# A change to a kernel

A Trainium2 kernel in Tile. Each change is traced through the code before it is run; then its result is given, and at the end why.

## The inputs

From the reference program:

~~~python
D_MODEL = 1024
BATCH = 1
SEQ = 1024
DEPTH = 1
CHUNK = 64
D_MIX = D_MODEL
HEAD_DIM = 64
GROUP_W = D_MIX // 4
A_GROUPS = GROUP_W // HEAD_DIM
A_BLOCK = 128
B_HEADS = GROUP_W // HEAD_DIM
B_PREV_CHUNKS = 8
B_BAND = (B_PREV_CHUNKS + 1) * CHUNK
REL_CLIP = 128
C_HEADS = GROUP_W // HEAD_DIM
IDX_HEADS = 8
IDX_DIM = 64
TOPK_MAX = 256
Q_BLOCK = 128
T5_BUCKETS = 32
T5_MAX_DIST = 128
N_MEM = 256
M_HEADS = GROUP_W // HEAD_DIM
DEEPNORM_ALPHA = (2 * DEPTH) ** 0.25
DEEPNORM_BETA = (8 * DEPTH) ** -0.25
LN_EPS = 1e-5
SPLITS = (GROUP_W, GROUP_W, GROUP_W,
          GROUP_W, GROUP_W, GROUP_W, GROUP_W,
          GROUP_W, GROUP_W, GROUP_W, GROUP_W,
          IDX_HEADS * IDX_DIM, IDX_DIM, IDX_HEADS,
          GROUP_W, GROUP_W)
D_IN = sum(SPLITS)
kernel_name = "hybrid_streaming_gmlp_band_dsa_mem"
_first_inputs = setup_inputs
_narrow_inputs = setup_inputs
~~~

The reference program's inputs, by name, type and shape:

~~~text
x: float32 [1, 1024, 1024]
mem: float32 [1, 256, 1024]
ln_in_g: float32 [1024]
ln_in_b: float32 [1024]
w_in: float32 [1, 1024, 3912]
b_in: float32 [1, 3912]
a_ln_g: float32 [1, 256]
a_ln_b: float32 [1, 256]
a_ws: float32 [1, 4, 128, 128]
a_bs: float32 [1, 4, 128]
b_rel: float32 [1, 4, 257]
t5_table: float32 [32, 4]
w_mem_kv: float32 [1, 1024, 512]
w_out: float32 [1, 1024, 1024]
b_out: float32 [1, 1024]
ln_g: float32 [1, 1024]
ln_b: float32 [1, 1024]
~~~

## The kernel

This version passes the check below. Parts that the changes do not touch are left out, as marked.

~~~python
import math
from contextlib import ExitStack
import numpy as np
import concourse.bass as bass
import concourse.tile as tile
from concourse import mybir
from concourse.masks import make_identity
from concourse._compat import with_exitstack
F32 = mybir.dt.float32
F32R = mybir.dt.float32r
F16 = mybir.dt.float16
BF16 = mybir.dt.bfloat16
U16 = mybir.dt.uint16
F8 = mybir.dt.int8
U32 = mybir.dt.uint32
AF = mybir.ActivationFunctionType
ALU = mybir.AluOpType
AX = mybir.AxisListType
PSUM = bass.MemoryType.PSUM
DRAM = bass.MemoryType.DRAM
P = 128
NB = 8
KT = 8
SEQ = 1024
DM = 1024
EPS = 1e-5
ALPHA = 2.0 ** 0.25
NEG = -1e30
LOW = -2e38
PSHIFT = 14.0 * math.log(2.0)
TOPK = 256
C0_FIRST, LATE = (0, 1, 6, 7, 5), "17 16 15 14 04 13 03 12 02 11 10"
HR = 2
WH = (0, 0)
MHB = 2
LAG_O = 14
OB, LB = 400, 0
LG_AT = 0
PRELOAD = (6,)
FIRST_LOADS = "xgmxmwxwx"
ML_V = (6,)
HR_V = 6
LB_V = (7, 6)
HR_S4 = 3
WO_V = 2
LAG, LAG_T, LAG_S, LAG_C = 22, 15, 4, 6
INDEX_ORDER, EARLY = "h0 q2 h1 q3 h2 h3", "a0 a1 m0 m1"
B0_ORDER, B1_ORDER, C0_PROJ = "g0 v1 g1 k0 k1", "q0 q1 k0 k1 v0 g0 v1 g1", "k0 k1 q0 q1 v0 g0 v1 g1"
RATES = (48, 64, 64, 64)
PRI = 10 ** 6
PACE = ((10,), (7,), (7,), (10,), (15,))
MASKS = (6, 7, 5), (4, 3, 2)
C1_STEPS = 40
C1_ORDER, C1_HELD, HELD_PARTS, HELD_STEPS = "k0 k1 v1 q1 v0 g1", "q0 g0", 5, 16
OUT_FROM, OUT_PER = 3, 1
S4, EV, WB, SB, BOOST = 8, 4, 5, 4, 400
TB = 4
INDEX_GROUPS = (2, 3), (4,), (5,), (6,), (7,)
BANKS = {"pp": 2, "qk": 2, "pt": 3, "pv": 1}
A_U, A_V, A_G, B_Q, B_K, B_V, B_G = 0, 256, 512, 768, 1024, 1280, 1536
C_Q, C_K, C_V, C_G, I_Q, I_K, I_W, M_Q, M_G = 1792, 2048, 2304, 2560, 2816, 3328, 3392, 3400, 3656
def f32(ap):
    return ap.bitcast(F32)
@with_exitstack
def tile_trunk(ctx, tc, x, mem, ln_in_g, ln_in_b, w_in, b_in, a_ln_g, a_ln_b, a_ws, a_bs,
               b_rel_rev, t5_table, w_mem, w_out, b_out, ln_g, ln_b, bucket1h, out):
    nc = tc.nc
    G, SP = nc.gpsimd, nc.sync
    class Engine:
        def __init__(self, engine):
            self.engine, self.after, self.last = engine, None, None
        def __getattr__(self, name):
            op = getattr(self.engine, name)
            def run(*a, **k):
                ins = op(*a, **k)
                self.last = ins.ins
                if self.after is not None:
                    tc.add_manual_dep(ins.ins, self.after.name, mybir.DependencyInfo(
                        mybir.DependencyClass.NoSync, mybir.DependencyReason.DATA), reason="filler")
                return ins
            return run
    PE, V, S = Engine(nc.tensor), Engine(nc.vector), Engine(nc.scalar)
    def run(steps):
        while True:
            try:
                next(steps)
            except StopIteration as e:
                return e.value
    cp = ctx.enter_context(tc.tile_pool(name="cp", bufs=1))
    gp = ctx.enter_context(tc.tile_pool(name="gp", bufs=1))
    ps = ctx.enter_context(tc.tile_pool(name="ps", bufs=1, space=PSUM))
    dp = ctx.enter_context(tc.tile_pool(name="dp", bufs=1, space=DRAM))
    ident = cp.tile([P, P], F32, name="ident")
    make_identity(nc, ident)
    mhalf = cp.tile([P, 1], F32, name="mhalf")
    V.memset(mhalf, -0.5)
    shift1 = cp.tile([P, 1], F32, name="shift1")
    V.memset(shift1, PSHIFT)
    one = cp.tile([P, 1], BF16, name="one")
    S.activation(one, mhalf, AF.Copy, scale=-2.0)
    def bcast(t, vec):
        n = vec.shape[-1]
        SP.dma_start(out=t, in_=bass.AP(tensor=vec.tensor, offset=vec.offset, ap=[[0, P], [1, n]]))
    def rstd_of(var, tmp):
        G.tensor_scalar(tmp, var, EPS, 0.0, ALU.add, ALU.add)
        G.tensor_tensor(tmp, tmp, mhalf, ALU.pow)
    col = {}
    bias = cp.tile([P, 31], F32, name="bias")
    hbias = cp.tile([P, 31], F32, name="hbias")
    spans = ((0, 26, P), (I_K, 1, 72), (M_Q, 4, P))
    for c0, n, _ in spans:
        for t in range(n):
            col[c0 + t * P] = len(col)
    def load_biases():
        V.memset(hbias, 0.0)
        for c0, n, m in spans:
            a = col[c0]
            SP.dma_start(out=bias[:m, a:a + n], in_=b_in[c0:c0 + n * m].rearrange("(t p) -> p t", p=m))
            V.tensor_scalar(hbias[:m, a:a + n], bias[:m, a:a + n], 0.5, None, ALU.mult)
    h_dram = [dp.tile([P, DM], F32, name=f"h_dram{r}") for r in range(NB)]
    gate_dram = [[dp.tile([P, 512], F32, name=f"gate{k}_{i}") for i in range(2)] for k in range(KT)]
    mix_dram = [dp.tile([P, KT, P], F32, name=f"mix{r}") for r in range(NB)]
    rows_dram = {g: dp.tile([4, 384], F32, name=f"rows_dram{g}") for g in "BC"}
    near_dram = {g: dp.tile([P, 4, 384], F32, name=f"near_dram{g}") for g in "BC"}
    hT = [[gp.tile([P, KT, 512], F32R, tag="big", bufs=4, name=f"hT{part}{i}") for part in "hl"] for i in range(2)]
    def hh(k, a, b):
        return hT[a // 512][0][:, k, a % 512:a % 512 + b - a]
    def hl(k, a, b):
        return hT[a // 512][1][:, k, a % 512:a % 512 + b - a]
    def s4(name, dt=F32R, shape=(P, SEQ)):
        return gp.tile(list(shape), dt, tag="s4", bufs=S4, name=name)
    def small(shape, name, bufs=3):
        return gp.tile(list(shape), F32, tag=name, bufs=bufs, name=name)
    def lane(base):
        was = tc.cur_priority
        tc.cur_priority = base
        return was
    ep = ctx.enter_context(ExitStack())
    E = ep.enter_context(tc.tile_pool(name="ep", bufs=1))
    def ev(name, bufs=EV):
        return E.tile([P, 512], F32, tag="ev", bufs=bufs, name=name)
    def bank(tag, name=None):
        return ps.tile([P, 512], F32, tag=tag, bufs=BANKS[tag], name=name or tag)
    loads = []
    def wblock(w, c0, m=P):
        raw = E.tile([P, KT, P], F32, tag="raw", bufs=2, name="raw")
        loads.append(SP.dma_start(out=raw[:, :, :m], in_=w[:, c0:c0 + m].rearrange("(k p) c -> p k c", p=P)).ins)
        ts = []
        if m < P:
            narrow = [gp.tile([P, 2, KT // 2, m], F32R, tag=tag, bufs=1, name="wnar") for tag in ("planes", "score6")]
        for q in range(2):
            t = E.tile([P, 2, 4, P], F32R, tag="w", bufs=WB, name="wblk") if m == P else narrow[q]
            r = raw[:, 4 * q:4 * q + 4, :m]
            if WH[0] <= len(loads) < WH[1]:
                G.tensor_scalar(t[:, 0], r, 1.0, 0.0, ALU.mult, ALU.add)
            else:
                S.activation(t[:, 0], r, AF.Copy)
            G.tensor_sub(t[:, 1], r, f32(t[:, 0]))
            ts.append(t)
        return ts
    def project(t, a, b, m=P, hi=hh, lo=hl, tag="pp"):
        acc = bank(tag, "acc")
        for k in range(KT):
            wh, wl = t[k // 4][:, 0, k % 4, :m], t[k // 4][:, 1, k % 4, :m]
            PE.matmul(acc[:m, :b - a], wh, hi(k, a, b), start=(k == 0), stop=False)
            PE.matmul(acc[:m, :b - a], wh, lo(k, a, b), start=False, stop=False)
            PE.matmul(acc[:m, :b - a], wl, hi(k, a, b), start=False, stop=(k == KT - 1))
            yield
        return acc
    HALVES = ((0, 512), (512, 1024))
    def silu_of(acc, bcol):
        hb = hbias[:, bcol:bcol + 1]
        xh, t = ev("xh"), ev("t")
        S.activation(xh, acc, AF.Identity, bias=hb, scale=0.5)
        S.activation(t, acc, AF.Tanh, bias=hb, scale=0.5)
        V.scalar_tensor_tensor(t, t, 1.0, xh, ALU.add, ALU.mult)
        return t
    def gelu_of(acc, bcol):
        xh, t = ev("xh"), ev("t")
        S.activation(xh, acc, AF.Identity, bias=hbias[:, bcol:bcol + 1], scale=0.5)
        S.activation(t, xh, AF.Square)
        G.tensor_scalar(t, t, 4 * 0.044715, 1.0, ALU.mult, ALU.add)
        G.tensor_mul(t, t, xh)
        S.activation(t, t, AF.Tanh, scale=2.0 * math.sqrt(2.0 / math.pi))
        V.scalar_tensor_tensor(t, t, 1.0, xh, ALU.add, ALU.mult)
        return t
    def v_parts(vT, dst, nblk, tag="pp"):
        pt = bank(tag, "vt")
        for j in range(nblk):
            PE.transpose(pt[:, j * P:(j + 1) * P], vT[:, j * P:(j + 1) * P], ident)
        src = pt[:, :nblk * P].rearrange("p (r h d) -> p r h d", r=nblk, h=2)
        res = ev("vr")
        rest = res[:, :nblk * P].rearrange("p (r h d) -> p r h d", r=nblk, h=2)
        S.activation(dst[:, :, :, 0, :], src, AF.Copy)
        V.tensor_sub(rest, src, dst[:, :, :, 0, :])
        V.tensor_copy(dst[:, :, :, 1, :], rest)
        G.tensor_sub(dst[:, :, :, 2, :], rest, dst[:, :, :, 1, :])
    def two_heads(q, k, pieces):
        last = None
        for accs, c, n, qs, ks in pieces:
            for t, (x, y) in enumerate(((q[0], k[0]), (q[1], k[0]), (q[0], k[1]))):
                for odd in range(2):
                    rows = slice(64 * odd, 64 * odd + 64)
                    ins = PE.matmul(accs[odd][:, c:c + n], x[rows, qs:qs + P], y[rows, ks:ks + n],
                                    start=(t == 0), stop=(t == 2))
                    if last is not None:
                        tc.add_manual_dep(ins.ins, last.name, mybir.DependencyInfo(
                            mybir.DependencyClass.NoSync, mybir.DependencyReason.DATA), reason="in turn")
                    last = ins.ins
    def two_banks():
        return bank("qk"), bank("pt", "qk")
    def pieces_of(n):
        return {640: ((0, 384), (384, 640)), 768: ((0, 384), (384, 768)), 896: ((0, 384), (384, 896)),
                1024: ((0, 512), (512, 1024))}.get(n, ((0, n),))
    g_in = s4("g_in", F32)
    b_col = cp.tile([P, KT], F32, name="b_col")
    mT = [s4(f"mT{i}", F32R, (P, 4, 256)) for i in range(4)]
    def x_load(rb):
        tag = ("S", "S", "S", "S", "s4", "score7", "v3", "v3")[rb]
        xt = gp.tile([P, DM], F32, tag=tag, bufs={"S": SB, "v3": 2, "s4": S4}.get(tag, 1), name="xt")
        SP.dma_start(out=xt, in_=x[rb * P:(rb + 1) * P, :])
        return xt
    def x_rows(rb, xt):
        st = E.tile([P, 2, 6], F32, tag="st", bufs=2, name="st")
        V.bn_stats(st[:, 0], xt[:, :512])
        V.bn_stats(st[:, 1], xt[:, 512:])
        mv = E.tile([P, 2], F32, tag="mv", bufs=2, name="mv")
        V.bn_aggr(mv, st)
        rs = E.tile([P, 1], F32, tag="rs", bufs=2, name="rs")
        with tc.high_priority(offset=BOOST):
            rstd_of(mv[:, 1:2], rs)
        V.scalar_tensor_tensor(xt, xt, mv[:, 0:1], g_in, ALU.subtract, ALU.mult)
        with tc.high_priority(offset=BOOST):
            S.activation(xt, xt, AF.Copy, scale=rs)
    def x_parts(half, xts):
        high, rest = hT[half]
        for k in range(KT):
            pt = bank(("pt", "qk")[k % 2], "xT")
            for j in range(4):
                PE.transpose(pt[:, j * P:(j + 1) * P], xts[j][:, k * P:(k + 1) * P], ident)
            begin = S.activation(high[:, k, :], pt, AF.Identity, bias=b_col[:, k:k + 1])
            end = V.scalar_tensor_tensor(rest[:, k, :], pt, b_col[:, k:k + 1], f32(high[:, k, :]), ALU.add, ALU.subtract)
        return end.ins, begin.ins
    def mem_load(r):
        mt = s4("mt", F32)
        SP.dma_start(out=mt, in_=mem[r * P:(r + 1) * P, :])
        return mt
    def mem_parts(r, mt):
        for q in range(2):
            pt = bank("pt")
            for j in range(4):
                k = 4 * q + j
                PE.transpose(pt[:, j * P:(j + 1) * P], mt[:, k * P:(k + 1) * P], ident)
            src, dst = pt.rearrange("p (a b) -> p a b", a=4), slice(r * P, (r + 1) * P)
            S.activation(mT[q][:, :, dst], src, AF.Copy)
            V.tensor_sub(mT[2 + q][:, :, dst], src, f32(mT[q][:, :, dst]))
    def mhi(k, a, b):
        return mT[k // 4][:, k % 4, a:b]
    def mlo(k, a, b):
        return mT[2 + k // 4][:, k % 4, a:b]
    def gate_half(t, c0, kt, i, tag="pp"):
        acc = yield from project(t, *HALVES[i], tag=tag)
        with tc.high_priority(offset=BOOST):
            g = silu_of(acc, col[c0])
        SP.dma_start(out=gate_dram[kt][i], in_=g)
    def parts_half(t, c0, parts, a, b):
        hi, lo = parts
        acc = yield from project(t, a, b)
        n, bc = b - a, bias[:, col[c0]:col[c0] + 1]
        with tc.high_priority(offset=BOOST):
            S.activation(hi[:, a:b], acc[:, :n], AF.Identity, bias=bc)
            V.scalar_tensor_tensor(lo[:, a:b], acc[:, :n], bc, f32(hi[:, a:b]), ALU.add, ALU.subtract)
    farB = cp.tile([P, 384], BF16, name="farB")
    V.memset(farB, 0.0)
    V.memset(farB[64:128, 0:64], NEG)
    xts, mts, w_kv = [], [], []
    for what in FIRST_LOADS:
        if what == "x":
            xts.append(x_load(len(xts)))
        if what == "m":
            mts.append(mem_load(len(mts)))
        if what == "w":
            w_kv.append(wblock(w_mem, len(w_kv) * P))
        if what == "g":
            bcast(g_in, ln_in_g)
    SP.dma_start(out=b_col, in_=ln_in_b.rearrange("(t p) -> p t", p=P))
    load_biases()
    for r in range(2):
        mem_parts(r, mts[r])
    for rb in range(4):
        x_rows(rb, xts[rb])
    def kv_of_mem(i):
        t = ev("kv")
        for pair in range(2):
            acc = run(project(w_kv[2 * i + pair], 0, 256, P, mhi, mlo))
            S.activation(t[:, pair * 256:pair * 256 + 256], acc[:, :256], AF.Copy)
            if not i:
                w_kv.append(wblock(w_mem, 256 + pair * P))
        return t
    km = kv_of_mem(0)
# ... lines 301 to 307 left out
    def ik_half(a, b):
        acc = run(project(wik, a, b, 72))
        bk = col[I_K]
        with tc.high_priority(offset=BOOST):
            for lo in (0, 64):
                S.activation(ikh[lo:lo + 64, a:b], acc[0:64, :], AF.Identity, bias=bias[0:64, bk:bk + 1])
            S.activation(iwT[64:72, a:b], acc[64:72, :], AF.Identity, bias=bias[64:72, bk:bk + 1])
            for lo in (0, 64):
                V.scalar_tensor_tensor(ikl[lo:lo + 64, a:b], acc[0:64, :], bias[0:64, bk:bk + 1],
                                       f32(ikh[0:64, a:b]), ALU.add, ALU.subtract)
    with tc.issue_after(loads[3]):
        xts += [x_load(rb) for rb in range(4, NB)]
    ik_half(0, 512)
    with tc.issue_after(first_half[0]):
        for rb in range(4, NB):
            x_rows(rb, xts[rb])
    run(gate_half(wmg, M_G, 6, 0, "pv"))
    second_half = x_parts(1, xts[4:])
    v3m_t = s4("v3m", BF16, (P, 2048))
# ... lines 327 to 329 left out
    ik_half(512, 1024)
    run(gate_half(wmg, M_G, 6, 1, "pv"))
    iw = cp.tile([P, NB, 8], F32, name="iw")
    km_t = s4("km", F32R, (P, 2, 2, 256))
    kmem = [(km_t[:, 0, i, :], km_t[:, 1, i, :]) for i in range(2)]
    with tc.issue_after(second_half[0]), tc.issue_after(second_half[1]):
        S.activation(km_t[:, 0], km.rearrange("p (i n) -> p i n", i=2), AF.Copy)
        V.tensor_sub(km_t[:, 1], km.rearrange("p (i n) -> p i n", i=2), f32(km_t[:, 0]))
    def near_table(g, t):
        SP.dma_start(out=rows_dram[g], in_=t)
        SP.dma_start(out=near_dram[g], in_=rows_dram[g].unsqueeze(0).to_broadcast([P, 4, 384]))
    def table_loads():
        rev, oh = ev("rev")[:4, :257], ev("oh")[:32, :384]
        tab = E.tile([32, 4], F32, name="tab")
        SP.dma_start(out=rev, in_=b_rel_rev)
        SP.dma_start(out=oh, in_=bucket1h)
        SP.dma_start(out=tab, in_=t5_table)
        return rev, oh, tab
    def tables(rev, oh, tab):
        nbt = ev("nbt")[:4, :384]
        V.memset(nbt, 0.0)
        V.tensor_scalar(nbt[:, 127:383], rev[:, 0:256], rev[:, 0:1], 8.0, ALU.subtract, ALU.mult)
        near_table("B", nbt)
        ptc = bank("pv", "oh")
        PE.matmul(ptc[:4, :384], tab, oh, start=True, stop=True)
        nct = ev("nct")[:4, :384]
        V.tensor_copy(nct, ptc[:4, :384])
        near_table("C", nct)
    RBS = list(range(2, NB))
    score = {rb: gp.tile([P, (rb + 1) * P], F32, name=f"score{rb}", tag=f"score{rb}") for rb in RBS}
    def iq_tile(j):
        t = wblock(w_in, I_Q + j * P)
        q = [s4("iqh"), s4("iql")]
        for a, b in ((256, 512), (512, 1024)):
            run(parts_half(t, I_Q + j * P, q, a, b))
        return q
    def index_heads(j, q):
        for rbs in INDEX_GROUPS:
            rs = {rb: [gp.tile([P, 1024], F32, tag="S", bufs=SB, name="relu") for _ in range(2)] for rb in rbs}
            pieces = [(rb, a, b, two_banks()) for rb in rbs for a, b in pieces_of((rb + 1) * P)]
            two_heads(q, (ikh, ikl), [(accs, 0, b - a, rb * P, a) for rb, a, b, accs in pieces])
            for rb, a, b, accs in pieces:
                for odd in range(2):
                    S.activation(rs[rb][odd][:, a:b], accs[odd][:, :b - a], AF.Relu, scale=0.125)
            for rb in rbs:
                n = (rb + 1) * P
                for odd in range(2):
                    h = 2 * j + odd
                    r = rs[rb][odd]
                    if h == 0:
                        V.tensor_scalar(score[rb], r[:, :n], iw[:, rb, h:h + 1], None, ALU.mult)
                    else:
                        V.scalar_tensor_tensor(score[rb], r[:, :n], iw[:, rb, h:h + 1], score[rb], ALU.mult, ALU.add)
    def gelu_half(t, c0, i):
        acc = yield from project(t, *HALVES[i])
        with tc.high_priority(offset=BOOST):
            return gelu_of(acc, col[c0])
    def gate_of_a(p):
        wu, wg = wblock(w_in, A_U + p * P), wblock(w_in, A_G + p * P)
        for i in range(2):
            u = yield from gelu_half(wu, A_U + p * P, i)
            acc = yield from project(wg, *HALVES[i], tag="pv")
            with tc.high_priority(offset=BOOST):
                g = silu_of(acc, col[A_G + p * P])
                G.tensor_mul(u, u, g)
            SP.dma_start(out=gate_dram[p][i], in_=u)
    table_parts = table_loads()
    iqs = [iq_tile(0)]
    with tc.issue_after(loads[-1]):
        for rb in range(NB):
            SP.dma_start(out=h_dram[rb], in_=xts[rb])
    tables(*table_parts)
    iqs.append(iq_tile(1))
    ptw = bank("pv", "iwt")
    for rb in range(NB):
        PE.transpose(ptw[:, rb * 8:rb * 8 + 8], iwT[64:72, rb * P:(rb + 1) * P], ident[64:72, 64:72])
    S.activation(iw, ptw[:, :64].rearrange("p (a b) -> p a b", a=NB), AF.Copy, scale=8.0 ** -0.5)
    wg7 = []
    def gates_of(order):
        for what, j in order.split():
            if what == "a":
                yield from gate_of_a(int(j))
            if what == "m":
                wg7.append(wg7[0] if wg7 else wblock(w_in, M_G + P))
                yield from gate_half(wg7[0], M_G + P, 7, int(j))
    for what, j in INDEX_ORDER.split():
        j = int(j)
        if what == "q":
            iqs.append(iq_tile(j))
        if what == "h":
            index_heads(j, iqs[j])
        run(gates_of(f"{what}{j}"))
        if what == "h" and j == 3:
            for rb in RBS:
                V.memset(score[rb][0:64, (rb + 1) * P - 64:(rb + 1) * P], LOW)
    def spread(pt, n):
        t = gp.tile([P, 10, P], F16, tag="pT", bufs=TB, name="pT")
        ph, pl = [t[:, a:a + 4].rearrange("p j q -> p (j q)") for a in (0, 4)]
        S.activation(ph[:, :n], pt[:, :n], AF.Copy)
        V.tensor_sub(pl[:, :n], pt[:, :n], ph[:, :n])
        return [ph[:, j * P:(j + 1) * P] for j in range(n // P)], [pl[:, j * P:(j + 1) * P] for j in range(n // P)]
    def turned(sc, n):
        row, nb = sc.bitcast(F16), n // P
        both = 4 * n <= 2048
        high, rest = row[:, 2 * n:3 * n], row[:, 3 * n:4 * n] if both else row[:, :n]
        G.tensor_scalar(high, sc[:, :n], 1.0, 0.0, ALU.mult, ALU.add)
        G.tensor_sub(rest, sc[:, :n], high)
        t = gp.tile([P, 10, P], F16, tag="pT", bufs=TB, name="pT")
        if both:
            SP.dma_start_transpose(out=t[:, :2 * nb, :], in_=row[:, 2 * n:4 * n])
        else:
            SP.dma_start_transpose(out=t[:, :nb, :], in_=high)
            SP.dma_start_transpose(out=t[:, nb:2 * nb, :], in_=rest)
        return [t[:, j] for j in range(nb)], [t[:, nb + j] for j in range(nb)]
    def pv_mm(pv, j, ph, pl, v3, first, last):
        PE.matmul(pv[:, j * 192:j * 192 + 192], ph, v3.rearrange("p t d -> p (t d)"),
                  start=first, stop=False)
        PE.matmul(pv[:, j * 192:j * 192 + 128], pl, v3[:, 0:2].rearrange("p t d -> p (t d)"),
                  start=False, stop=last)
    done = []
    def normalized(pv, rsum, kt):
        ri = small([P, 2], "ri")
        V.reciprocal(ri, rsum)
        o = small([P, 2, 64], "o", 2)
        done.append(V.tensor_reduce(o, pv[:, :384].rearrange("p (h t d) -> p h d t", h=2, t=3), AX.X, ALU.add).ins)
        for odd in range(2):
            S.activation(o[:, odd], o[:, odd], AF.Copy, scale=ri[:, odd:odd + 1])
        return o
    def gated(o, gate, dst):
        pt = bank("pt")
        PE.transpose(pt[:, :P], o.rearrange("p h d -> p (h d)"), ident)
        V.tensor_mul(dst, pt[:, :P], gate)
    def gate_of(kt, rb):
        t = gp.tile([P, P], F32, tag="gate", bufs=2, name="gate")
        SP.dma_start(out=t, in_=gate_dram[kt][rb // 4][:, (rb % 4) * P:(rb % 4 + 1) * P])
        return t
    def store_mix(kt, rb, t):
        SP.dma_start(out=mix_dram[rb][:, kt, :], in_=t)
    class Item:
        def __init__(self, scores, turn, values, close=None):
            self.scores, self.turn, self.values, self.close = scores, turn, values, close
    def parts_of(items):
        n = len(items)
        parts = []
        for t in range(n + 3):
            now, prev, prev2, prev3 = [items[t - d] if 0 <= t - d < n else None for d in range(4)]
            if now:
                parts.append(now.scores)
            if prev2:
                parts.append(prev2.values[-1])
            if prev:
                parts.append(prev.turn[0])
            if prev3 and prev3.close:
                parts.append(prev3.close)
            if prev:
                for turn, values in zip(prev.turn[1:], prev.values):
                    parts += [turn, values]
        return parts
    def parts_behind(items, d):
        n = len(items)
        parts = []
        for t in range(n + d + 1):
            now, then, past = [items[t - e] if 0 <= t - e < n else None for e in (0, d, d + 1)]
            if now:
                parts.append(now.scores)
            if then:
                parts.append(then.values[0])
            if past:
                parts.append(past.close)
            if then:
                parts += then.values[1:]
        return parts
    marks = []
    class Filler:
        def __init__(self, steps, engines, lag, priority=None):
            self.steps, self.engines, self.lag, self.owed, self.left = steps, engines, lag, 0.0, True
            self.priority = priority
        def take(self, n):
            self.owed += n
            while self.left and self.owed >= 1:
# ... lines 510 to 513 left out
                if self.priority is not None:
                    was = lane(self.priority)
                self.left = next(self.steps, run) is not run
                if self.priority is not None:
                    self.priority = lane(was)
                for e in self.engines:
                    e.after = None
        def finish(self):
            while self.left:
                self.take(1)
    def mark():
        marks.append({e: e.last for e in (PE, V, S)})
    def weave(parts, steps=None, n=0, pacing=(), lag=LAG):
        fillers = [(Filler(steps, (PE,), lag), n)] if steps else []
        for part in parts:
            part()
            mark()
            for f, n in (*fillers, *pacing):
                f.take(n / len(parts))
        for f, _ in fillers:
            f.finish()
    def mix_of_m(pair, rbs, q):
        d = {}
        def scores():
# ... lines 538 to 540 left out
            for odd in range(2):
                V.tensor_reduce(nb[:, odd], accs[odd].rearrange("p (r n) -> p r n", r=2), AX.X, ALU.max)
            S.activation(nb, nb, AF.Identity, bias=shift1, scale=-0.125)
            for r in range(2):
                d["rsum", r] = small([P, 2], "rsum", 5)
                sc = gp.tile([P, 1024], F32, tag="S", bufs=SB, name="sc")
                for odd in range(2):
                    S.activation(sc[:, odd * 256:odd * 256 + 256], accs[odd][:, 256 * r:256 * r + 256], AF.Exp,
                                 bias=nb[:, odd, r:r + 1], scale=0.125, accum_out=d["rsum", r][:, odd:odd + 1])
                d["p", r] = turned(sc, 512)
        def values(r):
            ph, pl = d["p", r]
            pv = bank(("pv", "pt")[r], "pv")
            for odd in range(2):
                for i in range(2):
                    pv_mm(pv, odd, ph[2 * odd + i], pl[2 * odd + i], v3m[pair][:, i, odd], i == 0, i == 1)
            d["o", r] = normalized(pv, d["rsum", r], 6)
        def close():
            for r, rb in enumerate(rbs):
                t = small([P, P], "mix", 2)
                gated(d["o", r], gate_of(6 + pair, rb), t)
                store_mix(6 + pair, rb, t)
        return Item(scores, [], [lambda: values(0), lambda: values(1)], close)
    def mix_of(kt, rb, kb0, st, near, far_of, last):
        by_dma = kt < 4
        q, k, v3 = st
        nk = rb + 1 - kb0
        n = nk * P
# ... lines 569 to 571 left out
        def scores():
            d["rsum"] = small([P, 2], "rsum", 5)
            d["sc"] = [gp.tile([P, 1024], F32, tag="S", bufs=SB, name="sc") for _ in range(2)]
# ... lines 575 to 590 left out
            nb = small([P, 2], "nb")
            S.activation(nb, mx[:, :, nmx[0] - 1], AF.Identity, bias=shift1, scale=-1.0)
            for odd in range(2):
                sc = d["sc"][odd]
# ... lines 595 to 597 left out
        def turn(odd, c):
            sc = d["sc"][odd]
            m = min(4, nk - c)
            pt = bank("pt")
            for j in range(m):
                PE.transpose(pt[:, j * P:(j + 1) * P], sc[:, (c + j) * P:(c + j + 1) * P], ident)
            d["p", odd, c] = spread(pt, m * P)
        def values(odd, c):
            if not odd and not c:
                d["pv"] = bank(("pv", "pt")[rb % 2 and by_dma], "pv")
            ph, pl = [part[c:] for part in d["p", odd]] if by_dma else d["p", odd, c]
            for j in range(min(4, nk - c)):
                pv_mm(d["pv"], odd, ph[j], pl[j], v3[:, kb0 + c + j, odd], c + j == 0, c + j == nk - 1)
            if odd and c == chunks[-1]:
                d["o"] = normalized(d["pv"], d["rsum"], kt)
        def close():
            last(lambda dst: gated(d["o"], gate_of(kt, rb), dst))
        steps = [(odd, c) for odd in range(2) for c in chunks]
        return [Item(scores, [] if by_dma else [lambda s=s: turn(*s) for s in steps], [lambda s=s: values(*s) for s in steps], close)]
    def queries_of_m(pair, q):
        wmq = wblock(w_in, M_Q + pair * P)
        q += [s4("mqh"), s4("mql")]
        for a, b in HALVES:
            yield from parts_half(wmq, M_Q + pair * P, q, a, b)
    def attention_of_m(pair, q):
        return parts_behind([mix_of_m(pair, (rb, rb + 1), q) for rb in range(0, NB, 2)], 1)
# ... lines 624 to 640 left out
    def a_norm(nat, vt):
        st = E.tile([P, 6], F32, tag="st", bufs=2, name="st")
        V.bn_stats(st, nat)
        mv = E.tile([P, 2], F32, tag="mv", bufs=2, name="mv")
        V.bn_aggr(mv, st)
        rs = E.tile([P, 1], F32, tag="rs", bufs=2, name="rs")
        rstd_of(mv[:, 1:2], rs)
        V.scalar_tensor_tensor(vt, nat, mv[:, 0:1], alg, ALU.subtract, ALU.mult)
        V.scalar_tensor_tensor(vt, vt, rs, alb, ALU.mult, ALU.add)
    def a_rows(ga):
        nat = s4("nat", F32)
        for r2 in range(2):
            pt = bank("pt", "avt")
            for r in range(2):
                for p in range(2):
                    c = (2 * r2 + r) * P
                    PE.transpose(pt[:, r * 256 + p * P:r * 256 + p * P + P], ga[p][:, c:c + P], ident)
            S.activation(nat[:, r2 * 512:r2 * 512 + 512], pt, AF.Copy)
        return nat
    gates_a = {}
    def a_norms(nat, r2):
        vts = gp.tile([P, 2, 256], F32, tag="vt", bufs=1, name="vt")
        for r in range(2):
            a_norm(nat[:, (2 * r2 + r) * 256:(2 * r2 + r + 1) * 256], vts[:, r])
        return vts
    def a_mix(vts, i, r2):
        if i not in gates_a:
            gates_a[i] = [gp.tile([P, 512], F32, tag="near", bufs=2, name="gate_a") for _ in range(2)]
# ... lines 669 to 682 left out
    def near_bias(g, pair):
        t = gp.tile([P, 2, 256], F32, tag="near", bufs=2, name=f"near{g}")
        d = near_dram[g]
        SP.dma_start(out=t, in_=bass.AP(tensor=d.tensor, offset=d.offset + 768 * pair + P - 1,
                                        ap=[[4 * 384 - 1, P], [384, 2], [1, 256]]))
        G.memset(t[0:64, :, 192:256], NEG)
        return t
    class Pair:
        def __init__(self, cq, ck, cv, cg, kt, pair, bank="pt"):
            self.c = [c + pair * P for c in (cq, ck, cv, cg)]
            self.kt, self.bank = kt + pair, bank
            self.w, self.turned = {}, []
        def weight(self, what):
            if what not in self.w:
                self.w[what] = wblock(w_in, self.c["qkvg".index(what)])
            return self.w[what]
        def piece(self, what, half):
            w, c = self.weight(what), self.c["qkvg".index(what)]
            if what == "q":
                if not hasattr(self, "q"):
                    self.q = [s4("qh"), s4("ql")]
                yield from parts_half(w, c, self.q, *HALVES[half])
            if what == "k":
                if not hasattr(self, "k"):
                    self.k = [s4("kh"), s4("kl")]
                yield from parts_half(w, c, self.k, *HALVES[half])
            if what == "g":
                yield from gate_half(w, c, self.kt, half)
            self.turn()
            if what == "v":
                if not hasattr(self, "v3"):
                    self.v3 = gp.tile([P, NB, 2, 3, 64], BF16, tag="v3", bufs=2, name="v3")
                acc = yield from project(w, *HALVES[half])
                with tc.high_priority(offset=BOOST):
                    vT = ev("vT")
                    S.activation(vT, acc, AF.Identity, bias=bias[:, col[c]:col[c] + 1])
                self.turned.append((vT, half))
        def turn(self):
            while self.turned:
                vT, half = self.turned.pop()
                v_parts(vT, self.v3[:, 4 * half:4 * half + 4], 4, self.bank)
        def all(self, order="q0 q1 v0 g0 v1 g1 k0 k1"):
            order = order.split()
            for i, (what, half) in enumerate(order):
                steps = self.piece(what, int(half))
                yield next(steps)
                if order[i + 1:] and order[i + 1][0] == "g":
                    self.weight("g")
                yield from steps
            self.turn()
        def stacks(self):
            return self.q, self.k, self.v3
    B = [Pair(B_Q, B_K, B_V, B_G, 2, p) for p in range(2)]
    C = [Pair(C_Q, C_K, C_V, C_G, 4, p, ("pt", "pp")[p]) for p in range(2)]
    mq = [[], []]
    ga = {}
    def gating_of_a(i, p):
        if not p:
            ga[i] = [None, None, [wblock(w_in, A_V), wblock(w_in, A_V + P)]]
        ga[i][p] = yield from gelu_half(ga[i][2][p], A_V + p * P, i)
    def first_filler():
        yield from gating_of_a(0, 0)
        yield from gating_of_a(0, 1)
        yield from queries_of_m(1, mq[1])
        nat = a_rows(ga[0])
        vts = a_norms(nat, 0)
        yield from gating_of_a(1, 0)
        steps = gating_of_a(1, 1)
        yield from some(steps, KT // 2)
        a_mix(vts, 0, 0)
        late.append(a_norms(nat, 1))
        yield from steps
    def some(steps, n):
        for _ in range(n):
            yield next(steps)
    late = []
    def second_filler():
        steps = B[0].piece("q", 0)
# ... lines 761 to 769 left out
        steps = B[0].all(B0_ORDER)
# ... lines 771 to 776 left out
    def junk():
        return gp.tile([P, 1024], BF16, tag="jk", bufs=1, name="jk")
    NR = len(RBS)
    NV = 3
    cnt = cp.tile([P, NR], F32, name="cnt")
    sgn = cp.tile([P, NR], F32, name="sgn")
    need = cp.tile([P, NR], F32, name="need")
    nn = cp.tile([P, NR], F32, name="nn")
    n511 = cp.tile([P, NR], F32, name="n511")
    nkey = cp.tile([P, NR], F32, name="nkey")
# ... lines 787 to 791 left out
    def search():
        thr = cp.tile([P, NR], U32, name="thr")
        cand = cp.tile([P, NR], U32, name="cand")
        bit = cp.tile([P, NR], U32, name="bit")
        c = cp.tile([P, NR], F32, name="c")
        v, s = slice(0, NV), slice(NV, NR)
        hi = cp.tile([P, NV], U32, name="hi")
        lo = cp.tile([P, NV], F32, name="lo")
        plane, low = [], []
        c0 = 0
        for i in range(NV):
            n = (RBS[i] + 1) * P
            plane.append(planes[:, c0:c0 + n])
            c0 += n
            V.tensor_copy(plane[-1], score[RBS[i]].bitcast(BF16).rearrange("p (n t) -> p n t", t=2)[:, :, 1])
            low.append(score[RBS[i]].bitcast(U16).rearrange("p (n t) -> p n t", t=2)[:, :, 0])
        V.memset(thr, 0)
        V.tensor_scalar(thr[:, s], thr[:, s], 1 << 31, None, ALU.bitwise_or)
        def counts_s():
            for i in range(NV, NR):
                n = (RBS[i] + 1) * P
                S.activation(E.tile([P, 1024], F8, tag="jka", bufs=1, name="jka")[:, :n], score[RBS[i]], AF.Sign,
                             bias=f32(cand[:, i:i + 1]), accum_out=c[:, i:i + 1])
        def settle(b):
            V.tensor_tensor(bit, c, bar, ALU.is_ge)
            V.scalar_tensor_tensor(thr, bit, b, thr, ALU.logical_shift_left, ALU.bitwise_or)
        for b in range(30, 15, -1):
            V.tensor_scalar(cand, thr, 1 << b, None, ALU.bitwise_or)
            counts_s()
            for i, y in enumerate(plane):
                V.tensor_scalar(junk()[:, :y.shape[-1]], y, f32(cand[:, i:i + 1]), None, ALU.is_ge, ALU.add,
                                accum_out=c[:, i:i + 1])
            settle(b)
            yield
        V.tensor_copy(hi, thr[:, v])
        V.tensor_scalar(cand[:, v], hi, 16, None, ALU.logical_shift_right)
        V.tensor_copy(lo, cand[:, v])
        for i, y in enumerate(plane):
            n = y.shape[-1]
            V.tensor_scalar(junk()[:, :n], y, f32(hi[:, i:i + 1]), None, ALU.is_gt, ALU.add, accum_out=c[:, i:i + 1])
            same = junk().bitcast(U16)[:, :n]
            V.tensor_scalar(same, y.bitcast(U16), lo[:, i:i + 1], None, ALU.is_equal)
            V.tensor_tensor(y.bitcast(U16), same, low[i], ALU.mult)
            yield
        V.tensor_sub(bar[:, v], bar[:, v], c[:, v])
        V.memset(thr[:, v], 0)
        for b in range(15, -1, -1):
            V.tensor_scalar(cand, thr, 1 << b, None, ALU.bitwise_or)
            counts_s()
            V.tensor_copy(lo, cand[:, v])
            for i, y in enumerate(plane):
                V.tensor_scalar(junk()[:, :y.shape[-1]], y.bitcast(U16), lo[:, i:i + 1], None, ALU.is_ge, ALU.add,
                                accum_out=c[:, i:i + 1])
            settle(b)
            yield
        V.tensor_tensor(thr[:, v], thr[:, v], hi, ALU.bitwise_or)
        t, u, d = f32(thr[:, s]), f32(cand[:, s]), c[:, s]
        V.tensor_scalar(t, t, -1.0, None, ALU.mult)
        V.tensor_scalar(d, t, 2.0 ** -126, None, ALU.is_ge)
        V.tensor_mul(t, t, d)
        V.scalar_tensor_tensor(u, t, 1.25 * 2.0 ** -24, t, ALU.mult, ALU.add)
        for i in range(NV, NR):
# ... lines 854 to 861 left out
    planes = gp.tile([P, max(2048, sum((rb + 1) * P for rb in RBS[:NV]))], BF16, tag="planes", bufs=1, name="planes")
# ... lines 863 to 869 left out
    bar = cp.tile([P, NR], F32, name="bar")
    V.tensor_copy(bar[:, :NV], need[:, :NV])
    V.scalar_tensor_tensor(bar[:, NV:], need[:, NV:], 2.0, nkey[:, NV:], ALU.mult, ALU.subtract)
    for i, rb in enumerate(RBS):
        S.activation(score[rb], score[rb], AF.Copy, scale=sgn[:, i:i + 1])
    vth = cp.tile([P, NR], F32, name="vth")
    left = cp.tile([P, NR], F32, name="left")
    def masks(rbs):
        for rb in rbs:
            i, n = RBS.index(rb), (rb + 1) * P
            v = vth[:, i:i + 1]
            S.activation(score[rb], score[rb], AF.Copy, scale=sgn[:, i:i + 1])
            V.tensor_scalar(junk()[:, :n], score[rb], v, None, ALU.is_gt, ALU.add, accum_out=left[:, i:i + 1])
            V.tensor_scalar(left[:, i:i + 1], left[:, i:i + 1], -1.0, float(TOPK), ALU.mult, ALU.add)
# ... lines 884 to 887 left out
            pr = planes[:, (i % 2) * 1024:(i % 2) * 1024 + 1024].bitcast(F16)
            V.tensor_tensor_scan(pr[:, :n], one.to_broadcast([P, n]), eq[:, :n], 0.0, ALU.mult, ALU.add)
            yield
            V.scalar_tensor_tensor(eq[:, :n], pr[:, :n], left[:, i:i + 1], eq[:, :n], ALU.is_gt, ALU.mult)
            yield
            V.scalar_tensor_tensor(score[rb], score[rb], v, eq[:, :n], ALU.is_lt, ALU.add)
            S.activation(score[rb], score[rb], AF.Copy, scale=NEG)
            yield
    def search_and_masks():
        yield from search()
        yield from masks(MASKS[0])
    topk = [Filler(search_and_masks(), (V, S), LAG_S, PRI)]
    def pace(i):
        return [(f, n) for f, n in zip(topk, PACE[i])]
    def early_steps():
        yield from gates_of(EARLY)
        yield from queries_of_m(0, mq[0])
    steps = early_steps()
    count = 2 * KT + sum({"a": 4, "m": 1}[what] * KT for what, _ in EARLY.split())
    weave([lambda: next(steps)] * count, None, 0, pace(0))
    run(steps)
    weave(attention_of_m(0, mq[0]), first_filler(), RATES[0], pace(1), LAG_T)
    weave(attention_of_m(1, mq[1]), second_filler(), RATES[1], pace(2), LAG_T)
    nearB = [near_bias("B", pair) for pair in range(2)]
    def mixes_of_b(pair):
        items = []
        for rb in range(NB):
            kb0 = max(0, rb - 4)
            nfar = max(0, (rb + 1 - kb0) * P - 256)
            def last(write, rb=rb):
                t = small([P, P], "mix", 2)
                write(t)
                store_mix(2 + pair, rb, t)
            items += mix_of(2 + pair, rb, kb0, B[pair].stacks(), lambda odd: nearB[pair][:, odd, :],
                            lambda lo, hi, nfar=nfar: farB[:, 384 - nfar + lo:384 - nfar + hi], last)
        return items
    weave(parts_behind(mixes_of_b(0), 2), B[1].all(B1_ORDER), RATES[2], pace(3), LAG_T)
# ... lines 925 to 928 left out
    def mixes_of_c(pair, rb, last):
        n = (rb + 1) * P
        def near(odd):
            if rb < 2:
                return nearC[pair][:, odd, :]
            t = gp.tile([P, 256], F32, tag="comb", bufs=2, name="comb")
            G.tensor_add(t, score[rb][:, n - 256:n], nearC[pair][:, odd, :])
            return t
        return mix_of(4 + pair, rb, 0, C[pair].stacks(), near, lambda lo, hi: score[rb][:, lo:hi], last)
    stored, opened = set(), {}
    def mixes_of_c0(rb):
        def last(write):
            if rb in opened:
                opened[rb](4, write)
            else:
                t = small([P, P], "mix", 2)
                write(t)
                store_mix(4, rb, t)
            stored.add(rb)
        return mixes_of_c(0, rb, last)
    nearC.append(near_bias("C", 1))
    later = Filler(masks(MASKS[1]), (V, S), LAG_C, PRI)
    weave(parts_of([it for rb in C0_FIRST for it in mixes_of_c0(rb)]), C[1].all(C1_ORDER), C1_STEPS, [(later, 15)])
    later.finish()
    L = None
    def mixes_of_c1(rb):
        d = {}
        def convert(a, b, src, eng):
            mh, ml = d["m"]
            S.activation(mh[:, a:b, :], src, AF.Copy)
            eng.tensor_sub(ml(a, b), src, f32(mh[:, a:b, :]))
        def load():
            opened[rb] = column
            if L:
                mh = L.tile([P, KT, P], F32R, tag="mh", bufs=MHB, name="mh")
                low = L.tile([P, KT, P], F32R, tag="ml", bufs=MHB, name="ml")
                raw = L.tile([P, KT, P], F32, tag="mixt", bufs=2, name="mixt")
                lows, raws = [[t[:, 0:4, :], t[:, 4:8, :]] for t in (low, raw)]
            else:
                mh = gp.tile([P, KT, P], F32R, tag="planes", bufs=1, name="mh")
                lows = [gp.tile([P, 4, P], F32R, tag=tag, bufs=1, name="ml") for tag in ("jk", "vt")]
                raws = [ev("mixt").rearrange("p (k c) -> p k c", k=4) for _ in range(2)]
            def ml(a, b):
                return lows[a // 4][:, a % 4:a % 4 + b - a, :]
            d["m"] = mh, ml
            for a, b in ((0, 4), (4, 5), (6, 8)) if rb in stored else ((0, 4), (6, 8)):
                src = raws[a // 4][:, a % 4:a % 4 + b - a, :]
                SP.dma_start(out=src, in_=mix_dram[rb][:, a:b, :])
                with tc.high_priority(offset=LB):
                    convert(a, b, src, V if rb in ML_V else G)
            ready.append((rb, mh, ml))
        def column(k, write):
            t = small([P, P], "mix", 2)
            write(t)
            with tc.high_priority(offset=OB):
                convert(k, k + 1, t.unsqueeze(1), V)
        def last(write):
            column(5, write)
            closed.add(rb)
        items = mixes_of_c(1, rb, last)
        first = items[0].scores
        def start():
            if rb not in opened and (L or not opened):
                load()
            first()
# ... lines 994 to 997 left out
    def hr_load(rb):
        hr = L.tile([P, DM], F32, tag="hr", bufs=HR, name="hr") if rb > HR_S4 else s4("hr", F32)
        SP.dma_start(out=hr, in_=h_dram[rb])
        return hr
    def project_out(rb, mh, ml):
# ... lines 1003 to 1011 left out
        st = L.tile([P, 4, 6], F32, tag="st", bufs=2, name="st")
        accs = []
        def step(i, k):
            c = slice(i * width, (i + 1) * width)
            acc = accs[c.start // 512][:, c.start % 512:c.start % 512 + width]
            wh, wl = [t[:, k % 4, c] for t in wo[k // 4]]
            PE.matmul(acc, mh[:, k, :], wh, start=(k == 0), stop=False)
            PE.matmul(acc, mh[:, k, :], wl, start=False, stop=False)
            PE.matmul(acc, ml(k, k + 1)[:, 0, :], wh, start=False, stop=(k == 5))
            if k == 5:
                with tc.high_priority(offset=OB):
                    V.tensor_add(hr[:, c], acc, hr[:, c])
                V.bn_stats(st[:, i], hr[:, c])
# ... lines 1025 to 1033 left out
        mv = L.tile([P, 2], F32, tag="mv", bufs=2, name="mv")
        V.bn_aggr(mv, st[:, :pieces])
        rs = L.tile([P, 1], F32, tag="rs", bufs=2, name="rs")
# ... lines 1037 to 1054 left out
    def out_filler():
        while True:
            if ready:
                yield from project_out(*ready.pop(0))
            yield None
# ... lines 1060 to 1062 left out
    parts = parts_of(items)
    wo = [[gp.tile([P, 4, DM], F32R, tag="big", bufs=4, name=f"wo{part}{i}") for part in "hl"] for i in range(2)]
    for k in range(KT):
        hi, lo = [t[:, k % 4, :] for t in wo[k // 4]]
        raw = E.tile([P, DM], F32, tag="raw", bufs=2, name="rawo")
# ... lines 1068 to 1076 left out
    L = ctx.enter_context(tc.tile_pool(name="lp", bufs=1, reuse_waits="tile"))
# ... lines 1078 to 1080 left out
    bo = L.tile([P, DM], F32, name="bo")
    bcast(bo, b_out)
    shift = L.tile([P, DM], F32, tag="hr", bufs=HR, name="shift")
    bcast(shift, ln_in_b)
    with tc.high_priority(offset=OB):
        V.scalar_tensor_tensor(bo, shift, ALPHA, bo, ALU.mult, ALU.add)
    rest = parts[HELD_PARTS:]
    steps = out_filler()
    weave_rest = Filler(steps, (PE,), LAG_O)
    for i, part in enumerate(rest):
        part()
        if i == LG_AT:
            lg = gp.tile([P, DM], F32, tag="planes", bufs=1, name="lg")
            bcast(lg, ln_g)
            lbs = [gp.tile([P, 512], F32, tag=tag, bufs=1, name="lb") for tag in ("jk", "vt")]
# ... lines 1096 to 1102 left out
_SHAPES = ["x", "mem", "ln_in_g", "ln_in_b", "w_in", "b_in", "a_ln_g", "a_ln_b", "a_ws", "a_bs",
           "b_rel_rev", "t5_table", "w_mem_kv", "w_out", "b_out", "ln_g", "ln_b", "bucket1h"]
def _bucket_one_hot():
    m = np.zeros((32, 384), np.float32)
    for t in range(383):
        rel = t - 255
        n = abs(rel)
        b = n if n < 8 else 7 + sum(n >= e for e in (8, 12, 16, 23, 32, 46, 64, 91))
        m[b + (16 if rel > 0 else 0), t] += 8.0
        m[15, t] -= 8.0
    return m
def kernel(**inputs):
# ... lines 1115 to 1121 left out
    for name in _SHAPES:
# ... lines 1123 to 1127 left out
        args.append(nc.dram_tensor("in_" + name, v.shape, mybir.dt.from_np(v.dtype), kind="ExternalInput").ap())
    o = nc.dram_tensor("out", (SEQ, DM), F32, kind="ExternalOutput").ap()
# ... lines 1130 to 1134 left out
~~~

## The check

Each version is built for the chip and then run in the instruction-level simulator with its race detector on. The run must end, and the outputs must be finite and agree with the reference within bounds. A version can fail by a data race, a semaphore race, a deadlock, NaN or inf, wrong values, a read of memory that it has not written, or a refusal by the build. The simulator fills memory that was never written with NaN and refuses most reads of bytes that still belong to an earlier tile. Tile gives a tile its slot at its first write; tiles of one tag take their slots in the order in which the code first writes them, while other ready work may be reordered; a deadlock over slots is found when the kernel is built.

## Change 1, to the kernel above

~~~diff
--- before.py
+++ after.py
@@ -442,18 +442,20 @@
             SP.dma_start_transpose(out=t[:, nb:2 * nb, :], in_=rest)
         return [t[:, j] for j in range(nb)], [t[:, nb + j] for j in range(nb)]
     def pv_mm(pv, j, ph, pl, v3, first, last):
-        PE.matmul(pv[:, j * 192:j * 192 + 192], ph, v3.rearrange("p t d -> p (t d)"),
-                  start=first, stop=False)
-        PE.matmul(pv[:, j * 192:j * 192 + 128], pl, v3[:, 0:2].rearrange("p t d -> p (t d)"),
-                  start=False, stop=last)
-    done = []
+        acc = pv[:, j * 64:j * 64 + 64]
+        def thrice(n):
+            return acc.unsqueeze(1).to_broadcast([P, n, 64])
+        if first:
+            PE.matmul(acc, ph, v3[:, 0], start=True, stop=False)
+        t = int(first)
+        PE.matmul(thrice(3 - t), ph, v3[:, t:3], start=False, stop=False)
+        PE.matmul(thrice(2), pl, v3[:, 0:2], start=False, stop=last)
     def normalized(pv, rsum, kt):
         ri = small([P, 2], "ri")
         V.reciprocal(ri, rsum)
         o = small([P, 2, 64], "o", 2)
-        done.append(V.tensor_reduce(o, pv[:, :384].rearrange("p (h t d) -> p h d t", h=2, t=3), AX.X, ALU.add).ins)
         for odd in range(2):
-            S.activation(o[:, odd], o[:, odd], AF.Copy, scale=ri[:, odd:odd + 1])
+            S.activation(o[:, odd], pv[:, odd * 64:odd * 64 + 64], AF.Copy, scale=ri[:, odd:odd + 1])
         return o
     def gated(o, gate, dst):
         pt = bank("pt")
~~~

### Trace

**Step 1. The diff, hunk by hunk.**
- `pv_mm`: the two matmuls into 192 and 128 columns at `j * 192` become writes to `acc = pv[:, j * 64:j * 64 + 64]`. An output broadcast, `thrice(n)`, names those 64 columns n times. PSUM tags `pv` and `pt`.
- A separate matmul for the first block: `PE.matmul(acc, ph, v3[:, 0], start=True, stop=False)`.
- `done = []` and its `done.append(V.tensor_reduce(...))` are removed.
- `normalized`: `S.activation` now reads `pv[:, odd * 64:odd * 64 + 64]` rather than `o`, and writes `o[:, odd]`. Tags `o` and `ri` stay.

**Step 2. Shapes and operand rules of the matmuls.**
A caller passes `v3m[pair][:, i, odd]` or `v3[:, kb0 + c + j, odd]` (the latter allocated `[P, NB, 2, 3, 64]`), each [128, 3, 64].
- First block: t = 1. `acc` [128, 64] against `v3[:, 0]` [128, 64]. Then `thrice(2)` [128, 2, 64] against `v3[:, 1:3]` [128, 2, 64]. Then `thrice(2)` against `v3[:, 0:2]`.
- Later block: t = 0. `thrice(3)` [128, 3, 64] against `v3[:, 0:3]`, then `thrice(2)` against `v3[:, 0:2]`.

Counts agree: 64, 128 and 192 moving columns, all at most 512. `ph` and `pl` are the stationary operands, unchanged F16, with BF16 `v3`. The broadcast sits in a free dimension, while dim 0 still steps one partition row, as the Trainium skill's SBUF page requires of operands. The output lies inside one bank, columns 0 to 127.

**Step 3. Does the start flag clear or overwrite the wrong data?**
First trip, head 0, block 0: `start=True` into columns 0:64 clears the written bits of the bank, then sets them for these 64 columns and overwrites. The next matmul has start False and finds bits set on every column it names, so each column is an addition. A start matmul over a repeated output would have overwritten twice, and the code avoids it with `if first`.

Middle trip, rb = 5 in group C, block 2: `first` is `c + j == 0`, false. `thrice(3)` adds the high, middle and low value parts, and `thrice(2)` adds `pl` times the first two.

Last trip, `c + j == nk - 1`: `stop=last` goes to the final `pl` matmul. When nk = 1, the same call is both first and last, and the three matmuls still run start, middle, stop.

Head 1 begins with start True in columns 64:128 and clears head 0's bits. Head 0 must therefore be finished. In `mix_of_m` the loop `for odd in range(2)` is outside `for i in range(2)`; in `mix_of`, `steps = [(odd, c) for odd in range(2) for c in chunks]` has all chunks of head 0 first. The PSUM page says only bits are cleared, not data, so head 0's sums survive. This place holds.

**Step 4. Does a repeated column within one matmul accumulate?**
`thrice(3)` sends moving column 0 to PSUM column 0, moving column 64 to it again, and moving column 128 a third time. The PSUM page states the rule for elements: where the bit is set, the output element is added to the destination. TensorE streams one moving column per cycle, so the repeats are 64 columns apart. By that per-element rule, the sum is old + ph·v0 + ph·v1 + ph·v2.

The Trainium skill does not say explicitly what a matmul does with a zero-step output. Its warning about repeated destinations concerns DMA writes, which are a different mechanism. An implementation that reads the old value once for all repeats would keep one addend: ph·v2 alone for `thrice(3)`, which loses the main part and gives wrong values. That is the remaining exposure; no printed line rules it out or shows it.

**Step 5. Does the result equal the old one?**
Before: parts at t = 0, 1, 2 were summed by `tensor_reduce` over `p h d t`. For t = 0 the columns held ph·v0 + pl·v0, for t = 1 ph·v1 + pl·v1, for t = 2 ph·v2. The new column holds exactly these five products summed over blocks. The first call gives ph·v0, then ph·v1 + ph·v2, then pl·v0 + pl·v1: all five, none twice. Only fp32 rounding order differs.

**Step 6. The moved read in `normalized`.**
`S.activation(o[:, odd], pv[:, odd * 64:...], AF.Copy, scale=ri[:, odd:odd + 1])`: ScalarE may read PSUM fp32 and write SBUF fp32. `ri` is written by `V.reciprocal(ri, rsum)` before. `o` [128, 2, 64] is filled by both trips, odd = 0 and 1, before `gated` transposes it as [128, 128]. The PSUM columns read, 0:128, are all written by the two heads; columns 128 to 383 are no longer written, and the only printed read of them went with the `tensor_reduce`. No stale read is left here.

**Step 7. Waits and bank conflicts.**
The reader of the bank changes from VectorE to ScalarE. The dependency of S on the PE writes and of the next `pv` tile's first write on the S reads comes from tile access tracking, which also serialises engines on one bank. ScalarE is in-order, and its reads follow reciprocals in the code. A zero-step write names the same 64 columns, so its range lies inside the tracked tile. No race appears.

**Step 8. Could slots lock?**
Tag `pv` has one bank. The chain is PE values, then S copy with V's `ri`, then the next `pv`. Previously V's reduce released the bank; now two S instructions do. They are emitted at the same point of `normalized`, before any later allocation of `pv` in code order, so the order stays acyclic. `e.last` for V becomes the reciprocal, an earlier instruction on the same engine, and fillers only follow it. No cycle arises.

**Step 9. The removed name `done`.**
The printed lines contain no other use of `done`. Some lines are left out, among them those in `take`, and nothing is guessed about them. No printed use remains broken.

**Step 10. Weighing.**
No certain fault follows from the printed lines. The riskiest new access is the repeated output of `thrice(3 - t)`; the nearest closing line is the separate `start=True` matmul under `if first:`, which sets the bits so that each repeated element adds. If repeats did not accumulate, wrong values would be met first. A pass is forecast, with that reservation.

Verdict before the run: it passes the check (chance of passing: 63 in 100).

### Result

The version was refused by the build.

~~~text
AssertionError: Matmult output 0 (pv_2237): the access pattern [[512, 128], [0, 2], [1, 64]] ([step, count] pairs, steps in elements) names some elements more than once. No semaphore wait can go between two writes of one instruction, and bass does not define which of them stays (an accumulating DMA loses additions). Name each element once, or split the instruction into several, each waiting for the one before to complete.
  line 565, in <lambda>: return Item(scores, [], [lambda: values(0), lambda: values(1)], close)
  line 558, in values: pv_mm(pv, odd, ph[2 * odd + i], pl[2 * odd + i], v3m[pair][:, i, odd], i == 0, i == 1)
  line 451, in pv_mm: PE.matmul(thrice(3 - t), ph, v3[:, t:3], start=False, stop=False)
  line 75, in run: ins = op(*a, **k)
~~~

## Trying a fix

The message refuses the output pattern of `PE.matmul(thrice(3 - t), ph, v3[:, t:3], start=False, stop=False)`. In `[[512, 128], [0, 2], [1, 64]]`, 512 is the row of the pv bank, 128 its partitions, and `[0, 2]` the step and count that `to_broadcast` gives. `values` passes `i == 0`, so t is 1 and 3 - t is 2: each of 64 columns is named twice. Step 4 weighed whether such repeats accumulate, but the build admits none. The same slip stands in `thrice(3)` for later blocks and `thrice(2)` for `pl`. The repair puts each product in its own matmul over `acc`, with start on the first block's first product and stop on the last. That keeps the sum in PSUM and the shorter `normalized`.

~~~diff
--- before.py
+++ after.py
@@ -444,11 +444,8 @@
     def pv_mm(pv, j, ph, pl, v3, first, last):
         acc = pv[:, j * 64:j * 64 + 64]
-        def thrice(n):
-            return acc.unsqueeze(1).to_broadcast([P, n, 64])
-        if first:
-            PE.matmul(acc, ph, v3[:, 0], start=True, stop=False)
-        t = int(first)
-        PE.matmul(thrice(3 - t), ph, v3[:, t:3], start=False, stop=False)
-        PE.matmul(thrice(2), pl, v3[:, 0:2], start=False, stop=last)
+        for t in range(3):
+            PE.matmul(acc, ph, v3[:, t], start=first and t == 0, stop=False)
+        for t in range(2):
+            PE.matmul(acc, pl, v3[:, t], start=False, stop=last and t == 1)
     def normalized(pv, rsum, kt):
         ri = small([P, 2], "ri")
~~~

Every output now names 64 columns once, and the five products per block add in TensorE queue order. Only one start falls on each head, and head 0 is complete before head 1 clears the written bits. No tile or space total changes. The new risks are a use of the removed `done` on a left-out line, reached only after this point of the build, and a slot order changed by the ScalarE release of the bank. Rounding changes only slightly. A pass is more likely than not. Chance of passing: 72 in 100.

The patched version passed the check.

The pass confirms that five matmuls per block, each naming 64 columns once, are accepted and give values within bounds; the patched version was not run on a chip. The patch cures the fault and keeps the sum in PSUM and the shorter `normalized`. It gives up the wide matmuls: five instructions per block replace two or three. The forecast's worry over a left-out use of `done` did not come true.

## Why change 1 failed

The deciding rule comes from the message: the output of one instruction must name each element once, since no wait can go between two of its writes. The Trainium skill's DMA page gives the like rule for a DMA destination; its PSUM page tells what the written bits do, which does not license a repeat within one output. Before the change, `pv_mm` wrote distinct columns from `j * 192`, and a separate `tensor_reduce` added the parts.

The trace in hindsight. Step 4 reached the right place and left it open. It stretched the PSUM rule, which tells what a matmul does to an element whose bit is set, into permission for one instruction to name an element several times, and set the DMA warning aside as "a different mechanism".

Step 2 closed operand legality on counts, bank and partition step; it never asked whether the output elements are distinct. Step 3 then took it as given that `thrice(3)` adds the high, middle and low value parts, although no such matmul can be built; what it says of the order of the two heads holds. Step 10 then offered `if first:` as the closing line, but that line only avoids a start matmul over a repeated output. Step 7 noted that the zero-step write names the same 64 columns and closed with "No race appears"; it weighed only waits between instructions, not two writes of one instruction.

Step 4's fallback outcome, wrong values from a lost addend, was not run, as the failing version was never built. Step 5's five products hold as arithmetic: the patched version sums the same five and agrees with the reference within bounds.

To carry over. When a change gives an instruction's output a broadcast, or any steps and counts under which its elements could overlap, write out the [step, count] pairs and check that each element is named once; in this case the builder refuses the repeat, even with accumulation intended.
